# A change to a kernel

A Trainium2 kernel in Tile. Each change is traced through the code before it is run; then its result is given, and at the end why.

## The inputs

From the reference program:

~~~python
D_MODEL = 1024
BATCH = 1
SEQ = 512
DEPTH = 1
HEAD_DIM = 64
ROPE_DIM = HEAD_DIM // 4
ROPE_THETA = 500000.0
Q_BLOCK = 128
A_HEADS = 8
A_KV_RANK = 256
A_TOPK_MAX = 256
IDX_HEADS = 8
IDX_DIM = 32
IDX_ROPE = IDX_DIM // 4
B_PATTERNS = ((128, 1), (512, 4), (2048, 16))
B_HEADS_PER_GROUP = 4
B_HEADS = B_HEADS_PER_GROUP * len(B_PATTERNS)
N_EXPERTS = 64
TOP_K = 8
N_GROUPS = 8
TOPK_GROUPS = 4
D_EXPERT = 256
D_SHARED = 256
ROUTED_SCALE = 2.5
MOE_BLOCK = 128
ALPHA = (2.0 * DEPTH) ** 0.25
BETA = (8.0 * DEPTH) ** -0.25
LN_EPS = 1e-5
RMS_EPS = 1e-6
IN_SIZES = (A_HEADS * HEAD_DIM, A_KV_RANK, ROPE_DIM, IDX_HEADS * IDX_DIM, IDX_DIM, IDX_HEADS,
            B_HEADS * HEAD_DIM, B_HEADS * HEAD_DIM, B_HEADS * HEAD_DIM, D_MODEL, D_MODEL)
IN_TOTAL = sum(IN_SIZES)
V_COL_BLOCK = 8
kernel_name = 'hybrid_dsa_dilated_moe_deepnorm'
~~~

The reference program's inputs, by name, type and shape:

~~~text
x: float32 [1, 512, 1024]
positions: int32 [1, 512]
w_in: float32 [1, 1024, 5432]
b_gate: float32 [1, 2048]
g_kv: float32 [1, 256]
w_uk: float32 [1, 256, 8, 48]
w_uv: float32 [1, 256, 8, 64]
w_branch_a: float32 [1, 512, 1024]
w_branch_b: float32 [1, 256, 1024]
w_o: float32 [1, 1024, 1024]
ln1_g: float32 [1, 1024]
ln1_b: float32 [1, 1024]
w_router: float32 [1, 1024, 64]
router_bias: float32 [1, 64]
w1_e: float32 [1, 64, 1024, 256]
w3_e: float32 [1, 64, 1024, 256]
w2_e: float32 [1, 64, 256, 1024]
ws1: float32 [1, 1024, 256]
ws3: float32 [1, 1024, 256]
ws2: float32 [1, 256, 1024]
ln2_g: float32 [1, 1024]
ln2_b: float32 [1, 1024]
~~~

## The kernel

This version passes the check below. Parts that the changes do not touch are left out, as marked.

~~~python
import math
from contextlib import ExitStack
import numpy as np
import concourse.bass as bass
import concourse.tile as tile
from concourse import mybir
F32 = mybir.dt.float32
F32R = mybir.dt.float32r
BF16 = mybir.dt.bfloat16
I32 = mybir.dt.int32
AF = mybir.ActivationFunctionType
OP = mybir.AluOpType
AX = mybir.AxisListType
PSUM = bass.MemoryType.PSUM
DRAM = bass.MemoryType.DRAM
S, D = 512, 1024
NE = 64
N_STAT = 4
N_SOLO = 2
N_TILE = N_STAT + N_SOLO + (NE - N_STAT - N_SOLO) // 2
ALPHA = 2.0 ** 0.25
NEG = -1.0e30
FILL = -3.0e38
REPL = -3.4e38
MAGIC = 12582912.0
TWO_PI = 6.283185307179586
# ... lines 27 to 29 left out
PI_LIM = 3.1415925
_C = {}
# ... lines 32 to 36 left out
NCST = _n
NCST1 = _C["ident"][0]
def const_pack():
# ... lines 40 to 42 left out
    def put(k, v):
        c[:, _C[k][0]:_C[k][1]] = v
# ... lines 45 to 62 left out
    put("rq", np.where((np.arange(128) // 64)[None, :] == (np.arange(128) // 64)[:, None], np.tile(rq, 2)[None], -7.0))
# ... lines 64 to 73 left out
    def kp(w):
        k = w.shape[0] // 128
        return np.ascontiguousarray(w.reshape(k, 128, -1).transpose(1, 0, 2))
# ... lines 77 to 115 left out
def hybrid_layer_kernel(tc, xT, xn, pos, w_idx, w_blk, w_uk, w_uv, w_ab, w_o, w_r, w_s13, w_s2, w_e, ln, b_gate,
# ... lines 117 to 119 left out
    V, A, T, G = nc.vector, nc.scalar, nc.tensor, nc.gpsimd
    mm = T.matmul
    cpool = es.enter_context(tc.tile_pool(name="cpool", bufs=1))
    pages = es.enter_context(tc.tile_pool(name="pages", bufs=16))
    spp = es.enter_context(tc.tile_pool(name="spp", bufs=3))
    xtp = es.enter_context(tc.tile_pool(name="xtp", bufs=2))
    w4 = es.enter_context(tc.tile_pool(name="w4", bufs=2))
    w2 = es.enter_context(tc.tile_pool(name="w2", bufs=7))
    sm = es.enter_context(tc.tile_pool(name="sm", bufs=2))
    ppj = es.enter_context(tc.tile_pool(name="ppj", bufs=4, space=PSUM))
    pss = es.enter_context(tc.tile_pool(name="pss", bufs=2, space=PSUM))
    pst = es.enter_context(tc.tile_pool(name="pst", bufs=1, space=PSUM))
    pso = es.enter_context(tc.tile_pool(name="pso", bufs=1, space=PSUM))
    dpool = es.enter_context(tc.tile_pool(name="dpool", bufs=1, space=DRAM))
    def page(shape, dt=F32, name="pg"):
        return pages.tile([128] + shape, dt, name=name, tag="g")
    def page_x(shape, dt=F32, name="px"):
        return xtp.tile([128] + shape, dt, name=name, tag="x")
    def t4(shape, dt=F32, name="t4"):
        return w4.tile([128] + shape, dt, name=name, tag="a")
    def t2(shape, dt=F32, name="t2"):
        return w2.tile([128] + shape, dt, name=name, tag="a")
    def small(shape, name, dt=F32, bufs=2):
        return sm.tile([128] + shape, dt, name=name, tag=name, bufs=bufs)
    def pj(name="pj"):
        return ppj.tile([128, 512], F32, name=name, tag="pj")
    def ps_s(name="ps_s"):
        return pss.tile([128, 512], F32, name=name, tag="s")
    def ps_t(dt=F32, n=512, name="ps_t"):
        return pst.tile([128, n], dt, name=name, tag="t")
    def ps_o(name="ps_o"):
        return pso.tile([128, 512], F32, name=name, tag="o")
    def weave(a, na, b, nb):
        acc = 0.0
        for _ in a:
            acc += nb / na
            while acc >= 1.0:
                acc -= 1.0
                next(b, None)
    def drain(g):
        for _ in g:
            pass
    xh = [page([4, 512], F32R, name=f"xh{i}") for i in range(2)]
    xl = [page([4, 512], F32R, name=f"xl{i}") for i in range(2)]
    def split_to(hi, lo, raw, eng=None):
        A.copy(hi, raw)
        (eng or V).tensor_tensor(lo, raw, hi, op=OP.subtract)
# ... lines 167 to 169 left out
    def load_x(i):
        xr = page([4, 512], name="xr")
        for q in range(4):
            nc.sync.dma_start(xr[:, q], xT[:, 4 * i + q])
            split_to(xh[i][:, q], xl[i][:, q], xr[:, q])
            yield
    c_all = cpool.tile([128, NCST - NCST1], F32, name="c_all")
# ... lines 177 to 179 left out
    tok_b = cpool.tile([128, 4, 2], BF16, name="tok_b")
    pos_i = cpool.tile([128, 8], I32, name="pos_i")
    bgh = cpool.tile([128, 16], F32, name="bgh")
    gkv = cpool.tile([128, 2], F32, name="gkv")
    rb = cpool.tile([128, NE], F32, name="rb")
    def C(k):
        a, b = _C[k]
        return c_t1[:, a:b] if b <= NCST1 else c_all[:, a - NCST1:b - NCST1]
    ident = C("ident")
    identr = cpool.tile([128, 128], F32R, name="identr")
    identb = cpool.tile([128, 128], BF16, name="identb")
    ut_b = cpool.tile([128, 128], BF16, name="ut_b")
    ones_b = cpool.tile([128, 128], BF16, name="ones_b")
# ... lines 193 to 204 left out
        V.tensor_scalar(bgh, bgh, 0.5, None, op0=OP.mult)
    sp_tags = [("sp", 3)]
    def work_tile(shape, dt, name):
        tag, bufs = sp_tags[0]
        sp_tags.append(sp_tags.pop(0))
        return spp.tile([128] + shape, dt, name=name, tag=tag, bufs=bufs)
    def parts(sp, a):
        return [sp[:, i].rearrange("p (a b) -> p a b", a=a) for i in range(2)]
    def split(raw, n, name="sp", eng=None, own=False):
        sp = page([2, n], F32R, name=name) if own else work_tile([2, n], F32R, name)
        hi, lo = parts(sp, raw.shape[1])
        split_to(hi, lo, raw, eng)
        return hi, lo
    feed, fed, ready = [], [0, 0, 0], []
    SPLITS, LOADS = 2, 4
# ... lines 220 to 222 left out
            def load(k=k, n=n, raw=[]):
                if not raw:
                    for _ in range(n if xload is not None else 0):
                        next(xload, None)
                    raw.append(page([n, N], name="raw"))
                    nc.sync.dma_start(raw[0], src[:, k:k + n])
                return raw[0]
# ... lines 230 to 251 left out
    def sub():
        if subs:
            lo, raw, hi = subs.pop(0)
            V.tensor_tensor(lo, raw, hi, op=OP.subtract)
    def x_nat(part, kt, c):
        return part[kt // 4][:, kt % 4, c * 128:(c + 1) * 128]
    def x_perm(part, kt, c):
        return part[kt // 4][:, kt % 4, c::4]
    def mm3(o_, ah, al, bh, bl, start, stop):
        mm(o_, lhsT=ah, rhs=bh, start=start, stop=False)
        mm(o_, lhsT=ah, rhs=bl, start=False, stop=False)
        mm(o_, lhsT=al, rhs=bh, start=False, stop=stop)
    late = []
    def flush():
        if late:
            next(late.pop(0), None)
# ... lines 268 to 290 left out
    def proj_tok(N, xsel, done):
        def prod(p_, kt, hi, lo, c):
            mm3(p_, xsel(xh, kt, c), xsel(xl, kt, c), hi, lo, kt == 0, kt == 7)
        return block(N, prod, done)
    cs = cpool.tile([128, 2, 8, 8], F32, name="cs")
    csi = cpool.tile([128, 2, 4, 4], F32, name="csi")
# ... lines 297 to 311 left out
        V.tensor_tensor(ang, ang, kk, op=OP.add)
# ... lines 313 to 315 left out
    def rope(q, H, nf, cos, sin):
        x = q.rearrange("p h (a f) -> p h a f", a=2)
        sh = [128, H, 2, nf]
        n = H * 2 * nf
        tmp = t2([2, n], name="rope")
        ta, tb = [tmp[:, i].rearrange("p (h a f) -> p h a f", h=H, a=2) for i in range(2)]
        V.tensor_tensor(ta, x, cos.unsqueeze(1).unsqueeze(1).broadcast_to(sh), op=OP.mult)
        V.tensor_tensor(tb, x, sin.unsqueeze(1).unsqueeze(1).broadcast_to(sh), op=OP.mult)
        V.tensor_tensor(x[:, :, 0], ta[:, :, 0], tb[:, :, 1], op=OP.subtract)
        V.tensor_tensor(x[:, :, 1], ta[:, :, 1], tb[:, :, 0], op=OP.add)
    def rsqrt(v, n, name):
        i_ = small([n], name + "_i", I32)
        V.tensor_single_scalar(i_, v.bitcast(I32), 1, op=OP.arith_shift_right)
        V.tensor_scalar(i_, i_, -1.0, float(0x5f3759df), op0=OP.mult, op1=OP.add)
        r_ = i_.bitcast(F32)
        q_ = small([n], name + "_q")
        for it in range(3):
# ... lines 333 to 338 left out
        return r_
    def rsqrt1(v, name):
        i_ = small([1], name + "_i", I32)
        V.tensor_single_scalar(i_, v.bitcast(I32), 1, op=OP.arith_shift_right)
        V.tensor_scalar(i_, i_, -1.0, float(0x5f3759df), op0=OP.mult, op1=OP.add)
        r_ = i_.bitcast(F32)
        vh = small([1], name + "_v")
        V.tensor_scalar(vh, v, -0.5, None, op0=OP.mult)
        for it in range(3):
            q_ = small([1], name + f"_q{it}")
            V.scalar_tensor_tensor(q_, r_, vh, r_, op0=OP.mult, op1=OP.mult)
            n_ = small([1], name + f"_n{it}")
            V.scalar_tensor_tensor(n_, q_, 1.5, r_, op0=OP.add, op1=OP.mult)
            r_ = n_
        return r_
    iqT = [page_x([4, 512], F32R, name=f"iqT{i}") for i in range(2)]
    iw_sb = cpool.tile([128, 4, 8], F32, name="iw_sb")
    ixs = {}
    def idx_done(c, ps):
        ix = t2([312], name="ix")
        A.copy(ix, ps[:, :312])
        ixs[c] = ix
    def idx_post():
        for c in range(4):
# ... lines 363 to 381 left out
            for h2 in range(2):
                pt = ps_t(F32R) if h2 else pso.tile([128, 512], F32R, name="ps_o", tag="o")
# ... lines 384 to 388 left out
            pt = pso.tile([128, 512], F32R, name="ps_o", tag="o")
# ... lines 390 to 415 left out
    def topk():
        for c in (1, 2, 3):
            acc = selb[c]
            for _ in range(16):
                m8 = small([8], "m8")
                V.max(out=m8, in_=acc)
                V.match_replace(out=acc, in_to_replace=m8, in_values=acc, imm_value=REPL)
                yield
            V.tensor_scalar(acc, acc, -3.2e38, NEG, op0=OP.is_gt, op1=OP.mult)
            chosen.add(c)
# ... lines 426 to 429 left out
    def ckv_done(c, ps):
        A.copy(ckr[:, c], ps[:, 0:256])
        A.copy(bv0[:, c], ps[:, 256:512])
        junk = t2([256], name="junk")
        V.tensor_tensor_reduce(out=junk, in0=ckr[:, c], in1=ckr[:, c], scale=1.0, scalar=0.0, op0=OP.mult,
                               op1=OP.add, accum_out=ssq[:, c:c + 1])
# ... lines 436 to 441 left out
        for _ in range(7):
# ... lines 443 to 451 left out
        def f(c, ps):
            qt = t2([8, 64], name="qt")
            A.copy(qt.rearrange("p h d -> p (h d)"), ps)
            yield
            rope(qt[:, :, 0:16], 8, 8, cs[:, 0, off + c], cs[:, 1, off + c])
            yield
            pt = ps_t()
            for j in range(4):
                T.transpose(pt[:, j * 128:(j + 1) * 128], qt[:, 2 * j:2 * j + 2].rearrange("p h d -> p (h d)"),
                            ident)
            A.copy(dst[:, :, c * 128:(c + 1) * 128], pt.rearrange("p (j q) -> p j q", j=4))
            yield
# ... lines 464 to 466 left out
    def uk_pieces():
        def load(uraw=[]):
            if not uraw:
                uraw.append(page([2, 2, 512], name="uraw"))
                nc.sync.dma_start(uraw[0][:, 0], w_uk)
                nc.sync.dma_start(uraw[0][:, 1], w_uv)
            return uraw[0]
        feed.extend((load, i, 1024, 0) for i in range(2))
    def ukuv():
        _, uh, ul = take()
# ... lines 477 to 484 left out
        _, uh, ul = take()
# ... lines 486 to 495 left out
    def gates(b):
        g_ = page([4, 512], name="gt")
        gt.append(g_)
        def prod(p_, kt, hi, lo, q):
            qs = slice(q * 128, (q + 1) * 128)
            mm3(p_, hi[:, qs], lo[:, qs], xh[kt // 4][:, kt % 4], xl[kt // 4][:, kt % 4], kt == 0, kt == 7)
        def done(q, p_):
            d = 2 * b + q % 2 + (8 if q >= 2 else 0)
            A.activation(g_[:, q], p_, AF.Tanh, scale=0.5, bias=bgh[:, d:d + 1])
        return block(512, prod, done)
    def along(b, n=1):
        for _ in range(n):
            next(b, None)
    def softmax_rows(ps, n, bias, mx, den, aw):
        nms = []
        for hh in range(2):
            V.tensor_tensor_reduce(out=aw[:, hh, :n], in0=ps[hh][:, :n], in1=bias, scale=1.0, scalar=-3.4e38, op0=OP.add,
                                   op1=OP.max, accum_out=mx[hh])
            nms.append(small([1], "nm", bufs=4))
            V.tensor_scalar(nms[hh], mx[hh], -0.125, None, op0=OP.mult)
        for hh in range(2):
            A.activation(aw[:, hh, :n], aw[:, hh, :n], AF.Exp, scale=0.125, bias=nms[hh], accum_out=den[hh])
# ... lines 518 to 534 left out
    def rows_of(aw, hh, n):
        return aw[:, 2, hh * n:(hh + 1) * n] if n <= 256 else aw[:, 2 + hh, :n]
    def att_tile():
        return spp.tile([128, 4, 512], F32, name="aw", tag="aw", bufs=2)
# ... lines 539 to 553 left out
    HALF = [slice(0, 64), slice(64, 128)]
    aoT = [None, None]
    def sparse_jobs():
        aoT[:] = [page([4, 512], F32R, name=f"aoT{i}") for i in range(2)]
        po = {}
        def job(c, j):
# ... lines 560 to 571 left out
            for hh in range(2):
                L = aw[:, hh, :n]
# ... lines 574 to 590 left out
    st0 = cpool.tile([128, 4, 2, 4], F32, name="st0")
    st1 = cpool.tile([128, 4, 2, 4], F32, name="st1")
    stn = cpool.tile([128, 4, 2, 4], F32, name="stn")
# ... lines 594 to 639 left out
    def dilated_join():
        od = ods[0]
        std = dpool.tile([S, 8], F32, name="std")
# ... lines 643 to 647 left out
        V.tensor_tensor(wgt[:, 0], st0[:, :, 0], mj, op=OP.subtract)
        V.tensor_tensor(wgt[:, 1], stn[:, :, 0], mj, op=OP.subtract)
        A.activation(wgt, wgt, AF.Exp, scale=0.125)
        dj = small([2, 4, 4], "dj", bufs=1)
        V.tensor_tensor(dj[:, 0], wgt[:, 0], st0[:, :, 1], op=OP.mult)
# ... lines 653 to 656 left out
        yield
        bo_ = boT[0] = page_x([2, 2, 512], F32R, name="boT")
        for j in range(2):
            pw = []
            for g in range(2):
                p_ = ps_s()
                for c in range(4):
                    wx = t2([2, 64], name="wx")
                    V.tensor_copy(wx, wgt[:, g, c, 2 * j:2 * j + 2].unsqueeze(2).broadcast_to([128, 2, 64]))
                    T.transpose(p_[:, c * 128:(c + 1) * 128], wx.rearrange("p a b -> p (a b)"), ident)
                pw.append(p_)
            bo = t2([512], name="bo")
            V.tensor_tensor(bo, od[:, 0, j], pw[0], op=OP.mult)
            bo1 = t2([512], name="bo1")
            V.tensor_tensor(bo1.rearrange("p (i r) -> p i r", r=4), od[:, 1, j].rearrange("p (r i) -> p i r", r=4),
                            pw[1].rearrange("p (i r) -> p i r", r=4), op=OP.mult)
# ... lines 673 to 676 left out
    def ab_load(b):
        raw = page([6, 256], name="rab")
        nc.sync.dma_start(raw, w_ab[b])
        lo_ = t4([2, 512], F32R, name="spb")
        hb, lb = [lo_[:, i].rearrange("p (a b) -> p a b", a=2) for i in range(2)]
        ha = split(raw[:, 0:4], 1024, "spa")
        split_to(hb, lb, raw[:, 4:6])
        return ha, (hb, lb)
    def branches(b, sab):
        g_ = gt[b]
        hl = sab[b]
        for d in range(2):
            ds_ = slice(d * 128, (d + 1) * 128)
            pa, pb = ps_s(), (ps_t() if d == 0 else ps_o())
            for k in range(4):
                mm3(pa, hl[0][0][:, k, ds_], hl[0][1][:, k, ds_], aoT[0][:, k], aoT[1][:, k], k == 0, k == 3)
            yield
            for k in range(2):
                mm3(pb, hl[1][0][:, k, ds_], hl[1][1][:, k, ds_], boT[0][:, 0, k], boT[0][:, 1, k], k == 0, k == 1)
            if d == 0 and b < 3:
                sab.append(ab_load(b + 1))
            ga, gb = g_[:, d], g_[:, 2 + d]
            V.scalar_tensor_tensor(ga, ga, 1.0, pa, op0=OP.add, op1=OP.mult)
# ... lines 700 to 702 left out
            for t in range(2):
                tt = slice(256 * t, 256 * t + 256)
                A.activation(mh[t][:, kd], ga[:, tt], AF.Copy, scale=0.5)
                V.scalar_tensor_tensor(ml[t][:, kd], ga[:, tt], 0.5, mh[t][:, kd], op0=OP.mult, op1=OP.subtract)
            yield
    def expert_load(q, eid=None, eng=()):
        src = w_e[q:q + 1] if eid is None else w_e[bass.ds(nc.sync.value_load(eid[0:1, bass.ds(q, 1)], min_val=0,
                                                                             max_val=NE - 1), 1)]
        r = []
        for i in range(3):
            t_ = page([2048], name="we")
            (G if i in eng else nc.sync).dma_start(t_, src[:, :, i * 2048:(i + 1) * 2048].rearrange("a p f -> p (a f)"))
            r.append(t_)
        return r
    def xl_all():
        yield from load_x(0)
        yield from load_x(1)
        load_consts()
        yield
        rope_tables()
    xld = xl_all()
    pieces(w_idx, 312, (1, 1, 2, 2, 2), xld)
    for j in (0, 5, None, 1, 2, 3, 4, 6, 7, 8, 9):
        if j is None:
            uk_pieces()
        else:
            pieces(w_blk[j], 512)
    with tc.manual_schedule(engines={mybir.EngineType.SP}):
        drain(proj_tok(312, x_nat, idx_done))
        drain(xld)
    def fill():
        yield from proj_tok(512, x_nat, ckv_done)
# ... lines 735 to 743 left out
        bv12 = dst["bv12"] = page([4, 512], name="bv12")
        yield from proj_tok(512, x_perm, lambda c, ps: A.copy(bv12[:, c], ps))
        for b in range(4):
            yield from gates(b)
    with tc.manual_schedule(engines={mybir.EngineType.PE, mybir.EngineType.DVE}):
        f_ = fill()
        ip, cn, sc_, tk = idx_post(), ckv_norm(), scores(), topk()
        for n in range(16):
            next(f_)
            if n >= 4:
                along(ip)
        drain(ip)
        for n in range(16):
            next(f_)
            along(cn)
            if n >= 1:
                along(sc_)
        drain(cn)
        for n in range(34):
            next(f_)
            along(sc_)
            if n == 10:
                drain(sc_)
            if n > 10:
                along(tk)
        bursts(dilated_jobs(0), f_, lambda job: 2, tk)
        sj = sparse_jobs()
        bursts(sj, f_, lambda job: 3 if job in sj[12:] else 2, tk)
    with tc.manual_schedule(engines={mybir.EngineType.PE}):
        bursts(dilated_jobs(1), f_, lambda job: 2)
        dj_ = dilated_join()
        next(dj_)
        for _ in range(12):
            next(f_, None)
        for _ in range(2):
            next(dj_)
            for _ in range(2):
                next(f_, None)
        mh[:] = [page([8, 256], F32R, name=f"mh{i}") for i in range(2)]
        ml[:] = [page([8, 256], F32R, name=f"ml{i}") for i in range(2)]
        sab = [ab_load(0)]
        drain(f_)
        sp_tags[:] = [("sp", 3), ("aw", 2), ("sp", 3), ("aw", 2), ("sp", 3)]
        for b in range(4):
            drain(branches(b, sab))
    def ln_bcast(i, name, eng=None):
        t_ = page([2, D], name=name)
        (eng or nc.scalar).dma_start(t_, bass.AP(tensor=ln.tensor, offset=ln.offset + 2 * i * D, ap=[[0, 128], [1, 2 * D]]))
        return t_
    def layer_norm(z, gb, o_, name):
        bs = small([2, 6], name + "_bs")
        for i in range(2):
            V.bn_stats(bs[:, i], z[:, i * 512:(i + 1) * 512])
        mv = small([2], name + "_mv")
        V.bn_aggr(mv, bs)
        ve = small([1], name + "_ve")
        V.tensor_scalar(ve, mv[:, 1:2], 1e-5, None, op0=OP.add)
        r_ = rsqrt1(ve, name)
        V.scalar_tensor_tensor(z, z, mv[:, 0:1], gb[:, 0], op0=OP.subtract, op1=OP.mult)
        V.scalar_tensor_tensor(o_, z, r_, gb[:, 1], op0=OP.mult, op1=OP.add)
    wts = {}
    ln1 = ln_bcast(0, "ln1")
    h_sb = [page_x([2, D], name=f"h{i}") for i in range(2)]
    hT = []
    s13, s2 = [], []
    wr_sb = t2([8, NE], name="wr_sb")
    nc.scalar.dma_start(wr_sb, w_r)
    pos1 = cpool.tile([128, 4, N_TILE], F32, name="pos1")
    pos0 = cpool.tile([128, 4, N_STAT], F32, name="pos0")
    hD = dpool.tile([S, D], F32, name="hD")
    accD = dpool.tile([S, D], F32, name="accD")
    HQ = 1
    HV = 1
    YG = 0
    hz = [h_sb[1 - c // 2][:, c % 2] for c in range(4)]
    OST = (1,2,5,8)
    GA = 2
    FL = (4,2,1,5,0,2,1)
    wo_sp = []
    def wo_pieces():
        for half in range(2):
            for k in (0, 4):
                raw = page([4, 512], name="raw")
                nc.sync.dma_start(raw, w_o[half][:, k:k + 4])
                for j in (0, 2):
                    yield half, k + j, split(raw[:, j:j + 2], 1024, "wo", own=len(wo_sp) >= 5)
    def wo_tile(c):
        ct = slice(c % 2 * 128, c % 2 * 128 + 128)
        ps = [pj() for _ in range(2)]
        src = wo_pieces() if c == 0 else iter(wo_sp)
        for half, k, (hi, lo) in src:
            if c == 0:
                wo_sp.append((half, k, (hi, lo)))
            if k == 0:
                hs = slice(half * 512, (half + 1) * 512)
                xt_ = t2([512], name="xt_")
                nc.scalar.dma_start(xt_, xn[:, c, hs])
            for r in range(2):
# ... lines 842 to 847 left out
    xsel = cpool.tile([128, 4, 4, NE], BF16, name="xsel")
    def route(c):
        cc = slice(c * 128, (c + 1) * 128)
        pl = ps_s()
        for kt in range(8):
            mm(pl[:, :NE], lhsT=hT[c // 2][:, c % 2, kt], rhs=wr_sb[:, kt], start=(kt == 0), stop=(kt == 7))
        yield
        rt = t2([4, NE], name="rt")
        s_, bi, wr_ = rt[:, 0], rt[:, 1], rt[:, 2]
        A.activation(s_, pl[:, :NE], AF.Tanh, scale=0.5)
        V.tensor_scalar(s_, s_, 0.5, 0.5, op0=OP.mult, op1=OP.add)
        V.tensor_tensor(bi, s_, rb, op=OP.add)
# ... lines 860 to 866 left out
        V.max(out=top, in_=gs)
        V.memset(top[:, 4:8], -REPL)
        rk = small([8], "rk")
        V.match_replace(out=rk, in_to_replace=top, in_values=gs, imm_value=REPL)
        V.tensor_scalar(rk, rk, -3.2e38, NEG, op0=OP.is_gt, op1=OP.mult)
        V.tensor_tensor(bg, bg, rk.unsqueeze(2).broadcast_to([128, 8, 8]), op=OP.add)
        e8 = small([8], "e8")
        V.max(out=e8, in_=bi)
        V.match_replace(out=bi, in_to_replace=e8, in_values=bi, imm_value=REPL)
# ... lines 876 to 879 left out
        V.tensor_reduce(ws, s_, axis=AX.X, op=OP.add)
        V.reciprocal(ws, ws)
        V.tensor_scalar(s_, s_, ws, 2.5, op0=OP.mult, op1=OP.mult)
        V.tensor_copy(xsel[:, c, 1], s_)
        V.tensor_tensor(wr_, s_, xsel[:, c, 1], op=OP.subtract)
        V.tensor_copy(xsel[:, c, 2], wr_)
        V.tensor_tensor(wr_, wr_, xsel[:, c, 2], op=OP.subtract)
        V.tensor_copy(xsel[:, c, 3], wr_)
    def h_rows(c):
        layer_norm(hz[c], ln1, hz[c], "ln1")
        (nc.scalar if HQ else nc.sync).dma_start(hD[c * 128:(c + 1) * 128], hz[c])
        yield
        if c % 2 == 0:
            hT.append(page([2, 8, 128], name=f"hT{c // 2}"))
        for q in range(2):
            pt = ps_t() if q == 0 else ps_o()
            for k in range(4):
                kk_ = 4 * q + k
                T.transpose(pt[:, k * 128:(k + 1) * 128], hz[c][:, kk_ * 128:(kk_ + 1) * 128], ident)
            dst_ = hT[c // 2][:, c % 2, 4 * q:4 * q + 4].rearrange("p k t -> p (k t)")
            if q and c == 3 and HV:
                V.tensor_copy(dst_, pt)
            else:
                A.copy(dst_, pt)
        yield
        ro = route(c)
        yield next(ro)
        ya = t4([D], name="ya")
        if YG:
            G.tensor_scalar(ya, hz[c], ALPHA, None, op0=OP.mult)
        else:
            A.activation(ya, hz[c], AF.Copy, scale=ALPHA)
        nc.scalar.dma_start(accD[c * 128:(c + 1) * 128], ya)
        yield from ro
    def places(dst_, selx, n):
        pp = ps_o()
        for c in range(4):
            for c2 in range(c + 1):
                mm(pp[:, c * n:(c + 1) * n], lhsT=(ut_b if c2 == c else ones_b), rhs=selx[:, c2], start=(c2 == 0),
                   stop=(c2 == c))
        V.tensor_tensor(dst_, pp[:, :4 * n].rearrange("p (c e) -> p c e", c=4), selx, op=OP.mult)
    tws = cpool.tile([128, 4, N_STAT, 3], BF16, name="tws")
    def one_hot(pos_, i):
        oh = t2([4, 128], BF16, name="oh")
        V.tensor_tensor(oh, C("iota1").unsqueeze(1).broadcast_to([128, 4, 128]),
                        pos_[:, :, i].unsqueeze(2).broadcast_to([128, 4, 128]), op=OP.is_equal)
        return oh
    def slot_mm(oh, qs, tw_):
        pl = ps_o()
        if qs is None or tw_ is not None:
            for c in range(4):
                mm(pl[:, 0:2], lhsT=oh[:, c], rhs=tok_b[:, c], start=(c == 0), stop=(c == 3))
        if tw_ is not None:
            for c in range(4):
                mm(pl[:, 2:2 + 3 * len(qs)], lhsT=oh[:, c],
                   rhs=tw_[:, c, qs[0]:qs[0] + len(qs)].rearrange("p q a -> p (q a)"), start=(c == 0), stop=(c == 3))
        return pl
    def slot_rows(pl):
        lo_ = small([1], "li", bufs=4)
        V.tensor_scalar(lo_, pl[:, 1:2], 512.0, None, op0=OP.add)
        ii = small([1], "ii", I32, bufs=8)
        V.tensor_tensor(ii, pl[:, 0:1], lo_, op=OP.add)
        return ii
    def slot_weights(pl, n):
        wv = small([2], "wv", bufs=8)
        V.tensor_reduce(wv[:, :n], pl[:, 2:2 + 3 * n].rearrange("p (q a) -> p q a", a=3), axis=AX.X, op=OP.add)
        return wv
    def tile_list(oh, qs, tw_):
        pl = slot_mm(oh, qs, tw_)
        return [slot_rows(pl), slot_weights(pl, len(qs))]
    tiles = [[q] for q in range(N_STAT + N_SOLO)]
    tiles += [[q, q + 1] for q in range(N_STAT + N_SOLO, NE, 2)]
    lists = {}
    Pm = cpool.tile([128, 128], BF16, name="Pm")
    eid = cpool.tile([1, NE], I32, name="eid")
    tw = cpool.tile([128, 4, NE, 3], BF16, name="tw")
    selq = cpool.tile([128, 4, NE], BF16, name="selq")
    selt = cpool.tile([128, 4, N_TILE], BF16, name="selt")
    def order():
        seld = t2([4, 2, NE], BF16, name="seld")
        V.tensor_copy(seld, xsel[:, :, 0].unsqueeze(2).broadcast_to([128, 4, 2, NE]))
        pc = ps_o()
        for c in range(4):
            mm(pc[:, 0:NE], lhsT=ones_b, rhs=xsel[:, c, 0], start=(c == 0), stop=(c == 3))
        for c in range(4):
            mm(pc[:, NE:NE + 2], lhsT=seld[:, c].rearrange("p a e -> p (a e)"), rhs=ones_b[:, 0:2], start=(c == 0),
               stop=(c == 3))
        cn = small([NE + 2], "cn", bufs=1)
        A.copy(cn, pc[:, 0:NE + 2])
        V.memset(cn[:, 0:N_STAT], -1.0)
        own = cn[:, NE:NE + 1]
        b1 = small([NE], "b1", bufs=1)
        V.scalar_tensor_tensor(b1, cn[:, 0:NE], own, C("lte"), op0=OP.is_equal, op1=OP.mult)
        V.scalar_tensor_tensor(b1, cn[:, 0:NE], own, b1, op0=OP.is_gt, op1=OP.add)
        rk = small([1], "rke", bufs=1)
        V.tensor_reduce(rk, b1, axis=AX.X, op=OP.add)
        sc = C("stat")
        V.tensor_scalar(rk, rk, sc[:, 0:1], sc[:, 1:2], op0=OP.mult, op1=OP.add)
        V.tensor_scalar(Pm, C("rq"), rk, None, op0=OP.is_equal)
        ecol = small([1], "ecol", BF16, bufs=1)
        V.tensor_copy(ecol, sc[:, 2:3])
        yield
        pe = ps_o()
        mm(pe[0:1, 0:NE], lhsT=ecol[0:NE], rhs=Pm[0:NE, 0:NE], start=True, stop=True)
        V.tensor_copy(eid, pe[0:1, 0:NE])
        pt = ps_t(BF16, 1024)
        for c in range(4):
            for a in range(2):
                T.transpose(pt[:, (2 * c + a) * 128:(2 * c + a + 1) * 128],
                            xsel[:, c, 2 * a:2 * a + 2].rearrange("p a e -> p (a e)"), identb)
        xT_ = t2([1024], BF16, name="xselT")
        A.copy(xT_, pt)
        yield
        for a in range(2):
            pq = pj()
            for c in range(4):
                mm(pq[:, c * 128:(c + 1) * 128], lhsT=xT_[:, (2 * c + a) * 128:(2 * c + a + 1) * 128], rhs=Pm,
                   start=True, stop=True)
            pv = pq.rearrange("p (c b e) -> p c b e", c=4, b=2)
            if a == 0:
                A.copy(selq, pv[:, :, 0])
                V.tensor_copy(tw[:, :, :, 0], pv[:, :, 1])
            else:
                V.tensor_copy(tw[:, :, :, 1], pv[:, :, 0])
                A.copy(tw[:, :, :, 2], pv[:, :, 1])
        q0 = N_STAT + N_SOLO
        V.tensor_copy(selt[:, :, :q0], selq[:, :, :q0])
# ... lines 1007 to 1010 left out
    nbi = cpool.tile([1, NE + 1], I32, name="nbi")
    def spill():
        q0 = N_STAT + N_SOLO
        pc = ps_o()
        for c in range(4):
            mm(pc[0:1, 0:N_TILE], lhsT=ones_b[:, 0:1], rhs=selt[:, c], start=(c == 0), stop=(c == 3))
        nt = t2([3, N_TILE], name="nt")[0:1]
        for b in range(3):
            V.tensor_scalar(nt[:, b], pc[0:1, 0:N_TILE], 128.5 + 128.0 * b, None, op0=OP.is_gt)
# ... lines 1020 to 1023 left out
        V.tensor_copy(nbi[:, q0 + 1:NE:2], nt[:, 0, q0:])
        nm_ = t2([1], name="nmx")[0:1]
        V.tensor_reduce(nm_, nt[:, 0], axis=AX.X, op=OP.max)
        V.tensor_copy(nbi[:, NE:NE + 1], nm_)
    xgs, xts = {}, {}
    def gather_rows(ii, xg):
        G.indirect_dma_start(out=xg, out_offset=None, in_=hD[:, :],
                             in_offset=bass.IndirectOffsetOnAxis(ap=ii[:, 0:1], axis=0),
                             bounds_check=S - 1, oob_is_err=False)
        return xg
    def gather(i):
        xgs[i] = gather_rows(lists[i][0], xg2[i // 2 % (GA - 1)][:, i % 2])
    def xpose_to(xt, xg, q):
        pt = ps_t()
        for k in range(4):
            kk_ = 4 * q + k
            T.transpose(pt[:, k * 128:(k + 1) * 128], xg[:, kk_ * 128:(kk_ + 1) * 128], ident)
        split_to(xt[:, 0, 4 * q:4 * q + 4], xt[:, 1, 4 * q:4 * q + 4], pt.rearrange("p (k t) -> p k t", k=4))
    def xpose(i, q):
        if q == 0:
            xts[i] = page_x([2, 8, 128], F32R, name="xt")
        xpose_to(xts[i], xgs[i], q)
    def act_si(ph, w_):
        si = t2([256], name="si")
        A.activation(si, ph[:, 0:256], AF.Silu)
        V.scalar_tensor_tensor(si, si, w_, ph[:, 256:512], op0=OP.mult, op1=OP.mult)
        return si
    def act_t(si):
        pt = ps_o()
        for f in range(2):
            T.transpose(pt[:, f * 128:(f + 1) * 128], si[:, f * 128:(f + 1) * 128], ident)
        at = t2([2, 2, 128], F32R, name="at")
        split_to(at[:, 0], at[:, 1], pt[:, :256].rearrange("p (f t) -> p f t", f=2))
        return at
    def finish(ii, py, last=False):
        y = t4([D], name="y")
        for n in range(2):
            if n and last:
                V.tensor_copy(y[:, n * 512:(n + 1) * 512], py[n])
            else:
                A.copy(y[:, n * 512:(n + 1) * 512], py[n])
        G.indirect_dma_start(out=accD[:, :], out_offset=bass.IndirectOffsetOnAxis(ap=ii[:, 0:1], axis=0),
                             in_=y, in_offset=None, compute_op=OP.add, bounds_check=S - 1, oob_is_err=False)
    sh_si = {}
    def shared(c):
        cc = slice(c * 128, (c + 1) * 128)
        p_ = pj()
        for kt in range(8):
            mm(p_, lhsT=hT[c // 2][:, c % 2, kt], rhs=s13[kt // 4][:, kt % 4], start=(kt == 0), stop=(kt == 7))
            yield
        si = t2([256], name="si")
        A.activation(si, p_[:, :256], AF.Silu)
        V.tensor_tensor(si, si, p_[:, 256:], op=OP.mult)
        sh_si[c] = si
    def shared_out(c):
        pt = ps_o()
        for f in range(2):
            T.transpose(pt[:, f * 128:(f + 1) * 128], sh_si[c][:, f * 128:(f + 1) * 128], ident)
        at = t2([2, 128], name="ats")
        A.copy(at, pt[:, :256].rearrange("p (f t) -> p f t", f=2))
        yield
        y = t4([D], name="ys")
        for n in range(2):
            py = pj()
            for f in range(2):
                mm(py, lhsT=at[:, f], rhs=s2[0][:, f, n * 512:(n + 1) * 512], start=(f == 0), stop=(f == 1))
                yield
            A.copy(y[:, n * 512:(n + 1) * 512], py)
        G.dma_start(accD[c * 128:(c + 1) * 128], y, accum_op=OP.add)
    def shared_all():
        yield from shared(0)
        yield from shared(1)
        yield from shared_out(0)
        yield from shared(2)
        yield from shared_out(1)
        yield from shared(3)
        yield from shared_out(2)
        yield
        yield from shared_out(3)
    sh_rest = shared_all()
    def fill_sh(n):
        for _ in range(n):
            next(sh_rest, None)
    LOOK = 2
    SHE = 2
    OHP = 1
    AHEAD = 4
    def prefetch(q):
        if q < NE and q not in wts:
            wts[q] = expert_load(q, None if q < N_STAT else eid)
    WL = ((),(0,),(),(1,),())
    EG = (0,1,2)
    PL = 5
    tile_of = {q: i for i, tl in enumerate(tiles) for q in tl}
    steps = []
    TE = 0
    for q in range(NE + 1):
        if q == NE - 1 and TE:
            steps += [(q - 1, 4), (q - 1, 5)] + [(q, p_) for p_ in range(4)]
            continue
        for p_ in range(4):
            if q < NE:
                steps.append((q, p_))
            if q > 0 and p_ in (2, 3):
                steps.append((q - 1, 2 + p_))
    pieces, lpend = {}, []
    todo = iter(steps)
    def split_next(eng=None):
        st_ = next(todo, None)
        if st_ is None:
            return
        q, p_ = st_
        if p_ == 0 and eng is None:
            for j in range(q + AHEAD + 1):
                prefetch(j)
        wp = wts[q][p_ // 2].rearrange("p (k n) -> p k n", k=4)
        pieces[st_] = split(wp[:, 2 * (p_ % 2):2 * (p_ % 2) + 2], 1024, eng=eng)
    A.activation(small([1], "warm", bufs=1), ident[:, 0:1], AF.Silu)
    with tc.manual_schedule(engines={mybir.EngineType.PE, mybir.EngineType.SP, mybir.EngineType.Pool}):
        ch = [h_rows(c) for c in range(4)]
        for c in range(4):
            for n, _ in enumerate(wo_tile(c)):
                if c and n in (0, 7):
                    next(ch[c - 1], None)
                elif c > 1 and n in (1, 2, 3):
                    next(ch[c - 2], None)
            for j in WL[c]:
                wts[j] = expert_load(j)
            if c == 0:
                for i in range(2):
                    s13.append(page([4, 512], name=f"s13{i}"))
                    nc.sync.dma_start(s13[i], w_s13[:, 4 * i:4 * i + 4])
                s2.append(page([2, D], name="s2"))
                nc.sync.dma_start(s2[0], w_s2)
        for j in WL[4]:
            wts[j] = expert_load(j)
        xg2 = [page([2, D], name=f"xg{i}") for i in range(GA - 1)]
        for _ in range(PL):
            split_next(G)
        next(ch[3])
        fill_sh(4)
        drain(ch[2])
        for x_ in xg2:
            G.memset(x_, 0.0)
        for n in FL[:3]:
            fill_sh(n)
            next(ch[3])
        fill_sh(FL[3])
        places(pos0, xsel[:, :, 0, 0:N_STAT], N_STAT)
        ohs = [one_hot(pos0, 0)]
        fill_sh(FL[4])
        for i in range(2):
            if i:
                ohs.append(one_hot(pos0, 1))
            lists[i] = [slot_rows(slot_mm(ohs[i], None, None))]
            gather(i)
        if 2 not in wts:
            wts[2] = expert_load(2, None, EG)
        drain(ch[3])
        for j in range(3):
            V.tensor_copy(tws[:, :, :, j], xsel[:, :, 1 + j, 0:N_STAT])
        ohs.append(one_hot(pos0, 2))
        fill_sh(FL[5])
        lists[2] = tile_list(ohs[2], tiles[2], tws)
        xpose(0, 0)
        fill_sh(1)
        xpose(0, 1)
        gather(2)
        ohs.append(one_hot(pos0, 3))
        od_ = order()
        next(od_)
        lists[3] = tile_list(ohs[3], tiles[3], tws)
        fill_sh(FL[6])
    for q in range(AHEAD):
        prefetch(q)
    LG = (1,)
    dummies, ln2 = [], []
    phs, sis, ats, pys = {}, {}, {}, {}
    with tc.manual_schedule():
        for n, (q, p_) in enumerate(steps):
            i = tile_of[q]
            first, last = q == tiles[i][0], q == tiles[i][-1]
            if n in OST:
                next(od_, None)
            if n in (2, 3):
                lists[n - 2] += tile_list(ohs[n - 2], tiles[n - 2], tws)[1:]
            if lpend and p_ == 3:
                j, oh = lpend.pop()
                lists[j] = tile_list(oh, tiles[j], tw)
            if p_ == 0 and first and n and i + GA < len(tiles):
                gather(i + GA)
            j = i + GA + 1
            if first and p_ == 1 + OHP and N_STAT <= j < len(tiles):
                lpend.append((j, one_hot(pos1, j)))
            if n == max(OST) + 1:
                spill()
            if i and n % SHE == 0 and next(sh_rest, 1) == 1 and not ln2:
                ln2.append(ln_bcast(1, "ln2", nc.sync))
                for i_ in range(5):
                    dummies.append(page([2048], name=f"dum{i_}"))
                    nc.sync.dma_start(dummies[-1][:, :8], pos.bitcast(F32))
            if p_ == 4 and q == NE - 2 and TE:
                sis[q] = act_si(phs.pop(q), lists[i][1][:, q - tiles[i][0]:][:, 0:1])
                ats[q] = act_t(sis.pop(q))
            if p_ == 0 and q > 0 and q - 1 in phs:
                sis[q - 1] = act_si(phs.pop(q - 1), lists[tile_of[q - 1]][1][:, q - 1 - tiles[tile_of[q - 1]][0]:][:, 0:1])
            while len(pieces) <= LOOK and len(pieces) < len(steps) - n:
                split_next()
            hi, lo = pieces.pop((q, p_))
            if p_ < 4:
                if p_ == 0:
                    phs[q] = ps_s()
                for r in range(2):
                    k = 2 * p_ + r
                    mm3(phs[q], xts[i][:, 0, k], xts[i][:, 1, k], hi[:, r], lo[:, r], k == 0, k == 7)
            else:
                f = p_ - 4
                if first and f == 0:
                    pys[i] = [pj(), pj()]
                for n_ in range(2):
                    mm3(pys[i][n_], ats[q][:, 0, f], ats[q][:, 1, f], hi[:, n_], lo[:, n_], first and f == 0,
                        last and f == 1)
                if last and f == 1:
                    finish(lists[i][0], pys.pop(i), n == len(steps) - 1)
            if p_ == 1 and q - 1 in sis:
                ats[q - 1] = act_t(sis.pop(q - 1))
            if p_ == 1 and last and i + 1 < len(tiles):
                xpose(i + 1, 0)
            if p_ == 4 and q + 2 < NE and q + 1 == tiles[tile_of[q + 1]][-1]:
                xpose(tile_of[q + 1] + 1, 1)
            if q == 0 and p_ == 2:
                xpose(1, 1)
            if q == NE - 1 and p_ == 3:
                sis[q] = act_si(phs.pop(q), lists[i][1][:, q - tiles[i][0]:][:, 0:1])
                ats[q] = act_t(sis.pop(q))
            if n == len(steps) - 4:
                for d_ in dummies:
                    G.memset(d_[:, :8], 0.0)
    def overflow():
        q0 = N_STAT + N_SOLO
        with tc.If(nc.values_load(nbi[0:1, NE:NE + 1], min_val=0, max_val=3) > 0):
            posq = t2([4, NE], name="posq")
            V.tensor_copy(posq[:, :, :q0], pos1[:, :, :q0])
            V.tensor_copy(posq[:, :, q0::2], pos1[:, :, q0:])
            V.tensor_copy(posq[:, :, q0 + 1::2], pos1[:, :, q0:])
            with tc.For_i(0, NE, 1) as q:
                with tc.If(nc.values_load(nbi[0:1, bass.ds(q, 1)], min_val=0, max_val=3) > 0):
                    w_ = expert_load(q, eid)
                    pc, wc = t2([4, 1], name="pc"), t2([4, 1, 3], BF16, name="wc")
                    V.tensor_copy(pc, posq[:, :, bass.ds(q, 1)])
                    V.tensor_copy(wc, tw[:, :, bass.ds(q, 1)])
                    for b in range(1, 4):
                        pb = t2([4, 1], name="pb")
                        V.tensor_scalar(pb, pc, -128.0 * b, None, op0=OP.add)
                        ii, wv = tile_list(one_hot(pb, 0), [0], wc)
                        xg = page([D], name="xgo")
                        G.memset(xg, 0.0)
                        gather_rows(ii, xg)
                        xt = page_x([2, 8, 128], F32R, name="xt")
                        xpose_to(xt, xg, 0)
                        xpose_to(xt, xg, 1)
                        ph = ps_s()
                        for p_ in range(4):
                            hi, lo = split(w_[p_ // 2].rearrange("p (k n) -> p k n", k=4)[:, 2 * (p_ % 2):][:, :2], 1024)
                            for r in range(2):
                                k = 2 * p_ + r
                                mm3(ph, xt[:, 0, k], xt[:, 1, k], hi[:, r], lo[:, r], k == 0, k == 7)
                        at = act_t(act_si(ph, wv[:, 0:1]))
                        py = [pj(), pj()]
                        for f in range(2):
                            hi, lo = split(w_[2].rearrange("p (k n) -> p k n", k=4)[:, 2 * f:2 * f + 2], 1024)
                            for n_ in range(2):
                                mm3(py[n_], at[:, 0, f], at[:, 1, f], hi[:, n_], lo[:, n_], f == 0, f == 1)
                        finish(ii, py)
    overflow()
    zs = [page([D], name="z") for _ in range(4)]
    mv = small([4, 2], "mv2", bufs=1)
    for c in range(4):
        nc.sync.dma_start(zs[c], accD[c * 128:(c + 1) * 128])
    rs = []
    for c in range(4):
        bs = small([2, 6], "bs2", bufs=4)
        for i in range(2):
            V.bn_stats(bs[:, i], zs[c][:, i * 512:(i + 1) * 512])
        V.bn_aggr(mv[:, c], bs)
        V.scalar_tensor_tensor(zs[c], zs[c], mv[:, c, 0:1], ln2[0][:, 0], op0=OP.subtract, op1=OP.mult)
        ve = small([1], "ve2", bufs=4)
        V.tensor_scalar(ve, mv[:, c, 1:2], 1e-5, None, op0=OP.add)
        r_ = rsqrt1(ve, ("ln1", "ln2")[c % 2])
        if c in LG:
            A.activation(zs[c], zs[c], AF.Copy, scale=r_)
            G.tensor_tensor(zs[c], zs[c], ln2[0][:, 1], op=OP.add)
        else:
            V.scalar_tensor_tensor(zs[c], zs[c], r_, ln2[0][:, 1], op0=OP.mult, op1=OP.add)
        nc.sync.dma_start(out[c * 128:(c + 1) * 128], zs[c])
    es.close()
_ORDER = ["xT", "xn", "pos", "w_idx", "w_blk", "w_uk", "w_uv", "w_ab", "w_o", "w_r", "w_s13", "w_s2", "w_e", "ln",
          "b_gate", "g_kv", "rbias", "cst"]
def kernel(**inputs):
    import concourse.bacc as _bacc
    from concourse.bass_utils import run_bass_kernel_spmd as _run
    nc = _bacc.Bacc("TRN2", target_bir_lowering=False, num_devices=1, dynamic_dma_scratch_size=2048)
    packed = pack_inputs(inputs)
    arrays, args = {}, []
    for name in _ORDER:
        a = np.ascontiguousarray(packed[name])
        arrays[f"in_{name}_dram"] = a
        args.append(nc.dram_tensor(f"in_{name}_dram", a.shape, mybir.dt.from_np(a.dtype), kind="ExternalInput").ap())
    args.append(nc.dram_tensor("out_0_dram", (S, D), F32, kind="ExternalOutput").ap())
    with tile.TileContext(nc) as tc:
        hybrid_layer_kernel(tc, *args)
    r = _run(nc, [arrays], core_ids=[0])
    return r.results[0]["out_0_dram"].reshape(1, S, D)
~~~

## The check

Each version is built for the chip and then run in the instruction-level simulator with its race detector on. The run must end, and the outputs must be finite and agree with the reference within bounds. A version can fail by a data race, a semaphore race, a deadlock, NaN or inf, wrong values, a read of memory that it has not written, or a refusal by the build. The simulator fills memory that was never written with NaN and refuses most reads of bytes that still belong to an earlier tile. Tile gives a tile its slot at its first write; tiles of one tag take their slots in the order in which the code first writes them, while other ready work may be reordered; a deadlock over slots is found when the kernel is built. The race detector takes semaphore waits and drains, with what follows from them, as order. Queue order serves between TensorE's matmuls and transposes, except in the row-tile case below; on another engine it does not order a compute instruction's write after an earlier compute instruction's read, whatever the distance. It also counts as data races, when nothing orders them, two engines on one PSUM bank and 32-partition quadrant, reads included; two matmuls from different row tiles of one tiling mode into one bank and quadrant; and two Pool instructions in which different Q7 cores both read or both write the same 16 partitions, the cores being counted from each operand's start partition. A wait on an engine's compute instruction covers its earlier compute instructions. Most reads of SBUF or PSUM bytes last written under another tensor's name are refused, padding included.

## Change 1, to the kernel above

~~~diff
--- before.py
+++ after.py
@@ -934,11 +934,13 @@
                 mm(pl[:, 2:2 + 3 * len(qs)], lhsT=oh[:, c],
                    rhs=tw_[:, c, qs[0]:qs[0] + len(qs)].rearrange("p q a -> p (q a)"), start=(c == 0), stop=(c == 3))
         return pl
+    rowf, last_rows = [], []
     def slot_rows(pl):
         lo_ = small([1], "li", bufs=4)
         V.tensor_scalar(lo_, pl[:, 1:2], 512.0, None, op0=OP.add)
         ii = small([1], "ii", I32, bufs=8)
         V.tensor_tensor(ii, pl[:, 0:1], lo_, op=OP.add)
+        rowf[:] = [(pl, lo_)]
         return ii
     def slot_weights(pl, n):
         wv = small([2], "wv", bufs=8)
@@ -1199,8 +1201,9 @@
     LG = (1,)
     dummies, ln2 = [], []
     phs, sis, ats, pys = {}, {}, {}, {}
-    with tc.manual_schedule():
-        for n, (q, p_) in enumerate(steps):
+    CUT = steps.index((tiles[-2][-1], 5)) + 1
+    def routed(n0, n1):
+        for n, (q, p_) in list(enumerate(steps))[n0:n1]:
             i = tile_of[q]
             first, last = q == tiles[i][0], q == tiles[i][-1]
             if n in OST:
@@ -1210,6 +1213,10 @@
             if lpend and p_ == 3:
                 j, oh = lpend.pop()
                 lists[j] = tile_list(oh, tiles[j], tw)
+                if j == len(tiles) - 1:
+                    rf = small([1], "rowf", bufs=1)
+                    V.tensor_tensor(rf, rowf[0][0][:, 0:1], rowf[0][1], op=OP.add)
+                    last_rows.append(rf)
             if p_ == 0 and first and n and i + GA < len(tiles):
                 gather(i + GA)
             j = i + GA + 1
@@ -1243,8 +1250,8 @@
                 for n_ in range(2):
                     mm3(pys[i][n_], ats[q][:, 0, f], ats[q][:, 1, f], hi[:, n_], lo[:, n_], first and f == 0,
                         last and f == 1)
-                if last and f == 1:
-                    finish(lists[i][0], pys.pop(i), n == len(steps) - 1)
+                if last and f == 1 and i < len(tiles) - 1:
+                    finish(lists[i][0], pys.pop(i))
             if p_ == 1 and q - 1 in sis:
                 ats[q - 1] = act_t(sis.pop(q - 1))
             if p_ == 1 and last and i + 1 < len(tiles):
@@ -1256,9 +1263,11 @@
             if q == NE - 1 and p_ == 3:
                 sis[q] = act_si(phs.pop(q), lists[i][1][:, q - tiles[i][0]:][:, 0:1])
                 ats[q] = act_t(sis.pop(q))
-            if n == len(steps) - 4:
+            if n == CUT - 1:
                 for d_ in dummies:
                     G.memset(d_[:, :8], 0.0)
+    with tc.manual_schedule():
+        routed(0, CUT)
     def overflow():
         q0 = N_STAT + N_SOLO
         with tc.If(nc.values_load(nbi[0:1, NE:NE + 1], min_val=0, max_val=3) > 0):
@@ -1279,7 +1288,7 @@
                         xg = page([D], name="xgo")
                         G.memset(xg, 0.0)
                         gather_rows(ii, xg)
-                        xt = page_x([2, 8, 128], F32R, name="xt")
+                        xt = page([2, 8, 128], F32R, name="xto")
                         xpose_to(xt, xg, 0)
                         xpose_to(xt, xg, 1)
                         ph = ps_s()
@@ -1297,25 +1306,76 @@
                         finish(ii, py)
     overflow()
     zs = [page([D], name="z") for _ in range(4)]
-    mv = small([4, 2], "mv2", bufs=1)
-    for c in range(4):
-        nc.sync.dma_start(zs[c], accD[c * 128:(c + 1) * 128])
-    rs = []
-    for c in range(4):
-        bs = small([2, 6], "bs2", bufs=4)
-        for i in range(2):
-            V.bn_stats(bs[:, i], zs[c][:, i * 512:(i + 1) * 512])
-        V.bn_aggr(mv[:, c], bs)
-        V.scalar_tensor_tensor(zs[c], zs[c], mv[:, c, 0:1], ln2[0][:, 0], op0=OP.subtract, op1=OP.mult)
-        ve = small([1], "ve2", bufs=4)
-        V.tensor_scalar(ve, mv[:, c, 1:2], 1e-5, None, op0=OP.add)
-        r_ = rsqrt1(ve, ("ln1", "ln2")[c % 2])
-        if c in LG:
-            A.activation(zs[c], zs[c], AF.Copy, scale=r_)
-            G.tensor_tensor(zs[c], zs[c], ln2[0][:, 1], op=OP.add)
-        else:
+    with tc.manual_schedule():
+        for c in range(4):
+            nc.sync.dma_start(zs[c], accD[c * 128:(c + 1) * 128])
+        routed(CUT, len(steps))
+        back = t2([4, 128], name="back")
+        for c in range(4):
+            V.tensor_scalar(back[:, c], C("iota1"), last_rows[0], 1.0 - 128.0 * c, op0=OP.subtract, op1=OP.is_equal)
+        y = t4([D], name="y")
+        py = pys.pop(len(tiles) - 1)
+        A.copy(y[:, :512], py[0])
+        V.tensor_copy(y[:, 512:], py[1])
+        zp = {}
+        def sums(c):
+            zp[c] = [(ps_s if c == 1 else pj)() for _ in range(2)]
+            for n_ in range(2):
+                mm(zp[c][n_], lhsT=ident, rhs=zs[c][:, n_ * 512:(n_ + 1) * 512], start=True, stop=False)
+            for n_ in range(2):
+                mm(zp[c][n_], lhsT=back[:, c], rhs=y[:, n_ * 512:(n_ + 1) * 512], start=False, stop=True)
+        mvs, chains = {}, {}
+        def stats(c):
+            bs = small([2, 6], "bs2")
+            for i in range(2):
+                V.bn_stats(bs[:, i], zp[c][i])
+                yield
+            mvs[c] = small([2], "mv2")
+            V.bn_aggr(mvs[c], bs)
+            yield
+        def rs_chain(c):
+            ve = small([1], "ve2")
+            V.tensor_scalar(ve, mvs[c][:, 1:2], 1e-5, None, op0=OP.add)
+            yield
+            i_ = small([1], "rs_i", I32)
+            V.tensor_single_scalar(i_, ve.bitcast(I32), 1, op=OP.arith_shift_right)
+            vh = small([1], "rs_v")
+            V.tensor_scalar(vh, ve, -0.5, None, op0=OP.mult)
+            yield
+            V.tensor_scalar(i_, i_, -1.0, float(0x5f3759df), op0=OP.mult, op1=OP.add)
+            yield
+            r_ = i_.bitcast(F32)
+            for it in range(3):
+                q_ = small([1], f"rs_q{it}")
+                V.scalar_tensor_tensor(q_, r_, vh, r_, op0=OP.mult, op1=OP.mult)
+                yield
+                n_ = small([1], f"rs_n{it}")
+                V.scalar_tensor_tensor(n_, q_, 1.5, r_, op0=OP.add, op1=OP.mult)
+                r_ = n_
+                yield r_
+        def centre(c):
+            for i in range(2):
+                h_ = slice(i * 512, (i + 1) * 512)
+                V.scalar_tensor_tensor(zs[c][:, h_], zp[c][i], mvs[c][:, 0:1], ln2[0][:, 0, h_], op0=OP.subtract,
+                                       op1=OP.mult)
+                yield
+        for c in range(3):
+            sums(c)
+        drain(stats(0))
+        for c in range(4):
+            ch_ = rs_chain(c)
+            for _ in range(2):
+                next(ch_)
+            for k, _ in enumerate(centre(c)):
+                r_ = next(ch_)
+            if c == 0:
+                sums(3)
+            for _ in (stats(c + 1) if c < 3 else ()):
+                r_ = next(ch_)
+            for r_ in ch_:
+                pass
             V.scalar_tensor_tensor(zs[c], zs[c], r_, ln2[0][:, 1], op0=OP.mult, op1=OP.add)
-        nc.sync.dma_start(out[c * 128:(c + 1) * 128], zs[c])
+            nc.sync.dma_start(out[c * 128:(c + 1) * 128], zs[c])
     es.close()
 _ORDER = ["xT", "xn", "pos", "w_idx", "w_blk", "w_uk", "w_uv", "w_ab", "w_o", "w_r", "w_s13", "w_s2", "w_e", "ln",
           "b_gate", "g_kv", "rbias", "cst"]
~~~

### Trace

1. Hunks in order.
- `slot_rows` stores `(pl, lo_)` in `rowf`: pool `pso` tag "o" (1 slot), `sm` tag "li" (4).
- The step loop becomes `routed(n0, n1)`, split at `CUT`.
- For the last tile list, new `rf` (tag "rowf", 1 slot) from `pl[:, 0:1]` and `lo_`.
- `finish` is skipped for tile 34; `pys[34]` (tag "pj", 4 slots) stays live.
- The dummy memsets move to `n == CUT - 1`; `routed(0, CUT)` runs before `overflow()`.
- In `overflow`, `xt` moves from tag "x" (2 slots) to tag "g" (16 slots).
- Tail: `zs` loads, `routed(CUT, ...)`, `back` (w2), `y` (w4), `zp` ("pj", "s"), statistics read from PSUM, inlined rsqrt with new `sm` tags.

2. Value of `CUT`. `tiles` has 6 + 29 = 35 entries, `tiles[-2] = [60, 61]`, `tiles[-1] = [62, 63]`. With `TE = 0`, round q emits (q,0), (q,1), (q,2), (q-1,4), (q,3), (q-1,5). Round 0 gives indices 0 to 3, and round q starts at 4 + 6(q-1). Round 62 starts at 370, so (61,5) is 375 and `CUT = 376`. Round 63 is 376 to 381, and (63,4), (63,5) are 382, 383. The second call runs (63,0), (63,1), (63,2), (62,4), (63,3), (62,5), (63,4), (63,5).

3. `rf`. Does `pl` still hold the rows when it is read? `lpend` gets j = 34 at i = 31 (q = 56, `p_ == 2`), popped at (56,3). The add is traced directly after `tile_list`, before any later `ps_o()`, so Tile keeps the tile until this read. One PSUM input, `lo_` in SBUF, F32 output, on the same engine as `slot_weights` before it: legal. `slot_rows` calls in `overflow` overwrite `rowf` later, but `last_rows[0]` is already fixed.

4. Tiles live across `overflow()`. A conditional block is scheduled as one unit, so a tile written before it and read after it keeps its slot throughout. The state at n = 375:
- `pieces`: the refill `while len(pieces) <= LOOK and ...` raises the count to 3, then one is popped. After n = 375 the splits for steps 376 and 377 remain.
- `phs[62]`: `ps_s()` at n = 370, last matmul at n = 374, read by `act_si` only at n = 376. It holds one of 2 "s" slots.
- `xts[34]`: `xpose(34, 0)` at (61,1), `xpose(34, 1)` at (62's round) (61,4)? The condition needs `q + 1` last in its tile and `q + 2 < NE`, so it fires at (60,4). Both halves are written before the cut and read at 376 onward; one "x" slot.
- `lists[34]`: one of 8 slots each in "ii" and "wv".
- `wts[62]`, `wts[63]`, `ln2`, `xg2`: pages.
- `pys[33]` is popped by `finish` at n = 375, so "pj" is empty.

5. Work-tile slots inside the block. `sp_tags` holds ("sp",3), ("aw",2), ("sp",3), ("aw",2), ("sp",3) and rotates one place per `work_tile`. Cyclically the order is sp, aw, sp, aw, sp, sp, aw. Two consecutive splits therefore hold either one "sp" and one "aw", or two "sp". At least one slot of each tag stays free. In `overflow` each `split` is consumed by its `mm3` calls before the next is needed, so one free slot per tag is enough. The rotation cannot leave both "aw" slots held.

6. Other tags inside the block. `ph = ps_s()` takes the one free "s" slot, and `act_si(ph, ...)` releases it before the next b. `py` needs 2 of 4 "pj". "ii" and "wv" have 7 free for 3 uses. Pages: held across are `wts[62]` (3, or fewer once read), `wts[63]` (3) and `ln2` (1); `wts[62][0]` and `[1]` were last read by splits before the cut. The five dummies are released at n = 375 by `G.memset(d_[:, :8], 0.0)`. The block needs `w_` (3), `xg`, `xt`. The new `xt` is 2·8·128·4 = 8192 bytes, equal to `page([2048])`, so the slot size is unchanged. Total under 16.

7. Do the dummies exist by n = 375? They are created when `sh_rest` is exhausted, on even n with i ≥ 1. `shared_all` has 32 + 20 + 1 = 53 yields, so at most 54 even steps: well before 375.

8. `accD` order. The `zs` loads are traced after `finish` for tile 33 and after the block's scatters, and no later write to `accD` exists now. Tile orders the reads after those writes. The four `zs` pages add 4 to about 5 held.

9. PSUM in the tail. `pys[34] = [pj(), pj()]` at (62,4). `sums(0)` takes the other two "pj". `sums(1)` takes both "s"; `phs[62]` and `phs[63]` were released by `act_si` at 376 and 380. `sums(2)` needs the slots of `py`, freed by `A.copy(y[:, :512], py[0])` and `V.tensor_copy(y[:, 512:], py[1])`, both traced earlier. `sums(3)` needs the slots of `zp[0]`, whose last readers are `stats(0)` and `centre(0)`, and `if c == 0: sums(3)` follows `centre(0)`. No cycle. Each tile is its own bank: `start=True` on the identity matmul, `stop=True` on the `back` matmul, one group per bank, 512 columns. In the two copies of `py`, ScalarE and VectorE read different banks.

10. Operands. `ident`, `zs`, `back`, `y` are all F32 in SBUF with 128 partitions. `centre` overwrites `zs[c]` after `zp[c]` is complete, which follows the matmul's read. `bn_stats` and the `centre` instruction each have one PSUM tensor input; the Trainium skill, PSUM — Partial Sum Buffer, allows one and excludes pointer scalars. `back` is 2048 bytes, smaller than `rt`-class 2 KiB limits already set by `t2([512])`.

11. Values of `back`. `back[s, c, j] = (iota1[j] - row[s] == 1 - 128c)`. `one_hot` compares `iota1` with inclusive 1-based positions, which fits `iota1[j] = j + 1`; then the test is `row = 128c + j`. The definitions of `iota1` and `tok_b` are in lines left out. Empty slots give `row = 0 + 0 + 512`, which `bounds_check=S - 1` dropped before; here j = 512 - 128c ≥ 128 matches nothing. Their `y` rows are multiplied by zero; they are finite, as `xg2` was zeroed and their weight `wv` is 0. `rf` is the same sum as `ii`, kept in F32.

12. Generator counts. `rs_chain` has 3 + 6 = 9 yields, with `r_` at yields 5, 7, 9. Consumption: 2, then 2 in `centre`, then 3 in `stats(c + 1)`, then `for r_ in ch_` takes 8 and 9, ending on the last `n_`. For c = 3 the final loop takes 5 to 9. "mv2" has 2 slots: `mvs[c]` is last read in `centre(c)`, before `mvs[c + 2]` is written. "bs2" and "rs_*" tiles die within their own c.

13. Weighing. No printed line gives a fault. The riskiest new state is the set of tiles held across the `If`/`For_i` block, above all `phs[62]` leaving one "s" slot and two pending splits; it closes on `act_si(ph, ...)` releasing each `ph` and on the `sp_tags` order. A slot deadlock at build is the remaining risk. The forecast is a pass.

Verdict before the run: it passes the check (chance of passing: 66 in 100).

### Result

The version deadlocked.

~~~text
DeadlockException: Deadlock detected!
Tile ps_s_11023 (needed by I-10933, BassTileConditionalBlock from kernel.py::1273) is waiting for a slot of tag 's' of pool 'pss' (bufs=2); only 1 of that tag's slots is held (by ps_s_10849), but this control-flow block can't start until as many are free as its body uses.
If the tiles on a line above must be live at the same time, raise bufs= for their tag or give some of them another tag.
  line 1393, in kernel: with tile.TileContext(nc) as tc:
~~~

## Trying a fix

Tag "s" of `pss` has 2 slots, and one is held by `ps_s_10849`, which by the code is `phs[62]`: first written at n = 370, read by `act_si` only at n = 376. `CUT = 376` puts `overflow()` between the two. The block's body writes three `ph = ps_s()`, one per `b`, so it uses both slots and must find both free before it starts; step 6 counted one. The holder's release comes after the block, hence the deadlock. The same rule catches the splits of steps 376 and 377, left in `pieces`: the body's 18 splits use every "sp" and "aw" slot. The repair must leave no tile held on a tag that the body fills. "pj" is empty at the cut; look-ahead can stop at `n1`.

~~~diff
--- before.py
+++ after.py
@@ -1235,5 +1235,5 @@
             if p_ == 0 and q > 0 and q - 1 in phs:
                 sis[q - 1] = act_si(phs.pop(q - 1), lists[tile_of[q - 1]][1][:, q - 1 - tiles[tile_of[q - 1]][0]:][:, 0:1])
-            while len(pieces) <= LOOK and len(pieces) < len(steps) - n:
+            while len(pieces) <= LOOK and len(pieces) < n1 - n:
                 split_next()
             hi, lo = pieces.pop((q, p_))
@@ -1292,5 +1292,5 @@
                         xpose_to(xt, xg, 0)
                         xpose_to(xt, xg, 1)
-                        ph = ps_s()
+                        ph = pj()
                         for p_ in range(4):
                             hi, lo = split(w_[p_ // 2].rearrange("p (k n) -> p k n", k=4)[:, 2 * (p_ % 2):][:, :2], 1024)
~~~

The body no longer uses "s", and `pieces` is empty at the cut, so "sp" and "aw" are free. "pj" is empty there too: `pys[33]` is finished and `pys[34]` is not yet written. `wts[63][0]` now stays held, making five pages beside the body's nine, within 16; "wv" holds one of 8 against three. The tail, never run so far, and the left-out definitions of `iota1` and `tok_b` remain the main risk. A pass is likelier than not. Chance of passing: 77 in 100.

The patched version passed the check.

The pass bears out that both edits together remove the deadlock. It does not show that the `n1` edit was needed, since neither ran alone, and the patched version was not run on a chip. For the check the patch cures the fault, and the change's tail stays. Given up is the look-ahead over the cut; the splits for steps 376 and 377 now come after the block.

## Why change 1 failed

The deciding rule comes from the message: a control-flow block starts only when as many slots of a tag are free as the tiles that its body itself first writes can use, however few of them are live at once. Before the change all 384 steps, the last `act_si` at 380 included, ran before `overflow()`, so every "s" tile was already released.

On a chip. The build stops while the instructions are being ordered, so no program exists and nothing reaches a chip.

The trace in hindsight. Step 4 found the held tile, and step 6 closed it wrongly: "`ph = ps_s()` takes the one free "s" slot, and `act_si(ph, ...)` releases it before the next b." It took slots one at a time, as straight-line code does, although step 4 had called the block "scheduled as one unit".

Step 5, "one free slot per tag is enough", rests on the same assumption. So do step 6's two "pj" slots for `py` and its single `xg` and `xt`: the body writes six `py` tiles, three `xg` and three `xt`. By count these still fit, since "pj" was empty and four held pages with the body's nine make 13 of 16. Step 13's "No printed line gives a fault" falls with step 6. The two pending splits were likely a second such fault, but no run showed it; the patched version leaves none pending at the cut.

Smaller errors about the failing version: only two pages of `wts[63]` are held, since the splits for steps 376 and 377 already read the first; `xg2` is last read before the cut; of `lists[34]` only the "wv" tile is held, since its "ii" tile is last read by `gather(34)` at (58,0) and `finish` for tile 34 is skipped; `back` equals `t2([512])` at 2048 bytes and is not smaller.

To carry over. Where tiles stay live across a `tc.If` or `tc.For_i` block, as when a change moves the block into the middle of a pipelined loop, list per tag the tiles written before the block and read after it. Compare the free slots with all that the tiles first written in the body can use of that tag, not with the peak of tiles live at once.
